# A change to a kernel

A Trainium2 kernel in raw Bass. Each change is traced through the code before it is run; then its result is given, and at the end why.

## The inputs

From the reference program:

~~~python
D_MODEL = 1024
BATCH = 1
SEQ = 512
DEPTH = 2
EPS = 1e-6
CONV_WIDTH = 4
N_BRANCHES = 4
BRANCH_WIDTH = D_MODEL // 2
SSM_HEADS = 8
SSM_HEAD_DIM = BRANCH_WIDTH // SSM_HEADS
SSM_GROUPS = 2
SSM_STATE = 64
SSM_CHUNK = 64
SSM_XBC = BRANCH_WIDTH + 2 * SSM_GROUPS * SSM_STATE
GDN_HEADS = 4
GDN_HEAD_DIM = BRANCH_WIDTH // GDN_HEADS
GDN_CHUNK = 64
GLA_HEADS = 4
GLA_VAL_DIM = BRANCH_WIDTH // GLA_HEADS
GLA_KEY_DIM = GLA_VAL_DIM // 2
GLA_GATE_RANK = 16
GLA_GATE_TAU = 16.0
GLA_CHUNK = 16
LRU_BLOCKS = 8
LRU_BLOCK_DIM = BRANCH_WIDTH // LRU_BLOCKS
LRU_C = 8.0
PEER_HEADS = 8
PEER_N_KEYS = 128
PEER_N_EXPERTS = PEER_N_KEYS * PEER_N_KEYS
PEER_QUERY_DIM = 256
PEER_HALF_DIM = PEER_QUERY_DIM // 2
PEER_TOPK = 16
PEER_TOKEN_BLOCK = 128
D_IN = sum(IN_SIZES)
kernel_name = "hybrid_ssd_gdn_gla_rglru_peer_adaln"
~~~

The reference program's inputs, by name, type and shape:

~~~text
x: float32 [1, 512, 1024]
c: float32 [1, 1024]
w_ada: float32 [2, 1024, 6144]
b_ada: float32 [2, 6144]
norm_mix_w: float32 [2, 1024]
norm_ffn_w: float32 [2, 1024]
w_in: float32 [2, 1024, 10016]
ssm_conv_w: float32 [2, 4, 768]
ssm_conv_b: float32 [2, 768]
ssm_dt_bias: float32 [2, 8]
ssm_a_log: float32 [2, 8]
ssm_d: float32 [2, 8]
ssm_norm_w: float32 [2, 512]
gdn_conv_w: float32 [2, 4, 1536]
gdn_a_log: float32 [2, 4]
gdn_dt_bias: float32 [2, 4]
gdn_norm_w: float32 [2, 128]
gla_w_gate: float32 [2, 16, 256]
gla_b_gate: float32 [2, 256]
gla_norm_w: float32 [2, 128]
lru_conv_w: float32 [2, 4, 512]
lru_conv_b: float32 [2, 512]
lru_w_a: float32 [2, 8, 64, 64]
lru_b_a: float32 [2, 512]
lru_w_x: float32 [2, 8, 64, 64]
lru_b_x: float32 [2, 512]
lru_lambda: float32 [2, 512]
w_branch: float32 [2, 4, 512, 1024]
w_out: float32 [2, 1024, 1024]
peer_w_q: float32 [2, 1024, 2048]
peer_sub_keys: float32 [2, 8, 2, 128, 128]
peer_u: float32 [2, 16384, 1024]
peer_v: float32 [2, 16384, 1024]
final_norm_w: float32 [1024]
~~~

## The kernel

This version passes the check below. Parts that the changes do not touch are left out, as marked.

~~~python
from contextlib import ExitStack
import numpy as np
# ... lines 3 to 8 stand in the diff
AX = mybir.AxisListType
P = 128
DEPTH, D, T = 2, 1024, 512
KD = D // P
NC = T // P
WIDTH = D // 2
NW = WIDTH // P
EPS = 1e-6
SSM_H, SSM_P, SSM_G = 8, 64, 2
GDN_H, GLA_H, GLA_K = 4, 4, 64
NHEAD = SSM_H + GDN_H
GLA_TAU, LRU_C = 16.0, 8.0
RANK = 16
# ... lines 22 to 27 stand in the diff
N_ZT, N_MERGE = 16, 32
SMALL = 32
_V = [("b_ada", 48), ("nmix", 8), ("nffn", 8), ("taps", N_CONV * 4), ("cbias", N_CONV), ("gla_b", 2),
      ("lru_ba", 4), ("lru_bx", 4), ("lru_lam", 4), ("ssm_d", 4), ("ssm_nw", 4), ("gdn_nw", 1),
      ("gla_nw", 1), ("dt_bias", NHEAD), ("a_log", NHEAD)]
V, NV = {}, 0
for _n, _w in _V:
    V[_n] = (NV, NV + _w)
    NV += _w
LEVELS = [2, 4, 8, 16, 32, 64]
CONSTS = ["ident", "ones", "tri", "neg", "iota", "lv1"] + [f"lv{s}" for s in LEVELS]
# ... lines 39 to 46 stand in the diff
    c[:, 0:P] = np.eye(P)
    c[:, C_OFF["ones"]:][:, :P] = 1
    c[:, C_OFF["tri"]:][:, :P] = j <= i
    c[:, C_OFF["neg"]:][:, :P] = np.where(j <= i, 0, -1e30)
    c[:, C_OFF["iota"]:][:, :P] = i
    for s in [1] + LEVELS:
# ... lines 53 to 59 stand in the diff
    return c, sel.reshape(rows, rows * P)
def build(nc, a, out, debug=None):
    debug = debug or {}
    made, names, numbers = {}, [], []
    def S(name):
        if name not in made:
            made[name] = nc.alloc_semaphore(name, num=numbers.pop(0)) if numbers else nc.alloc_semaphore(name)
        return made[name]
    def clear_since(before):
        done = [n for n in made if n not in before]
        nums = sorted(made[n].num for n in done)
        assert nums == list(range(nums[0], nums[0] + len(nums)))
        nc.all_engine_barrier(sems_to_clear=range(nums[0], nums[-1] + 1))
        for n in done:
            nc.release_semaphore(made.pop(n))
# ... lines 75 to 81 stand in the diff
            names.append(name)
            return stack.enter_context(nc.sbuf_tensor(f"{name}_{len(names)}", shape, dt))
        bank = [ctx.enter_context(nc.psum_tensor(f"bank{i}", [P, T], F32)) for i in range(8)]
        xT = sb(ctx, "xT", [P, KD, T])
        cst = sb(ctx, "cst", [P, NCONST])
# ... lines 87 to 89 left out
        mod = sb(ctx, "mod", [P, 6 * KD])
        gain = sb(ctx, "gain", [P, 2 * KD])
# ... lines 92 to 94 left out
        def v(name, i=0, n=None):
            lo, hi = V[name]
            return vec[:, lo + i:(lo + i + n) if n else hi]
        eps = cst[:, C_EPS:C_EPS + 1]
        zero = cst[:, C_EPS + 1:C_EPS + 2]
        with nc.Block() as block:
            @block.sync
            def _(sp):
                for dst, src in ((xT[:], a["x"]), (cst[:], a["consts"]), (cact[:], a["c"]), (fnw[:], a["fnw"])):
                    sp.dma_start(dst, src).then_inc(S("start_loaded"), 16)
            @block.scalar
            def _(act):
# ... lines 107 to 113 stand in the diff
                def _(act):
                    for k in range(KD):
                        nc.scalar.activation(hT[:, k, :], xT[:, k, :], ACT.Square, bias=zero).then_inc(sq, 1)
                    act.wait_ge(mm, 1)
                    nc.scalar.activation(rinv[:], bank[0][:], ACT.Sqrt, bias=eps, scale=1.0 / D).then_inc(rt, 1)
                    for k in range(KD):
                        act.wait_ge(nm, k + 1)
                        if shift is None:
                            nc.scalar.activation(hT[:, k, :], hT[:, k, :], ACT.Identity, bias=zero,
                                                 scale=g[:, k:k + 1]).then_inc(dn, 1)
                        else:
                            nc.scalar.activation(hT[:, k, :], hT[:, k, :], ACT.Identity, bias=shift[:, k:k + 1],
                                                 scale=g[:, k:k + 1]).then_inc(dn, 1)
                    act.wait_ge(dn, KD)
                @block.tensor
                def _(pe):
                    for k in range(KD):
                        pe.wait_ge(sq, k + 1)
                        last = nc.tensor.matmul(bank[0][:], C("ones"), hT[:, k, :], start=k == 0, stop=k == KD - 1)
                    last.then_inc(mm, 1)
                @block.vector
                def _(dve):
                    dve.wait_ge(rt, 1)
                    nc.vector.reciprocal(rinv[:], rinv[:]).then_inc(rc, 1)
# ... lines 138 to 143 stand in the diff
                t = a[name]
                dims = " ".join(f"d{i}" for i in range(len(t.shape)))
                rest = dims[3:]
                return t[bass.ds(layer, 1)].rearrange(f"{dims} -> (d0 {rest.split(' ')[0]}) {' '.join(rest.split(' ')[1:])}")
            with ExitStack() as ph, nc.Block() as block:
# ... lines 149 to 151 left out
                def _(sp):
                    sp.sem_inc(S("ada_free"), 2)
                    sp.dma_start(vec[:], lay("vecs")).then_inc(S("vec_loaded"), 16)
# ... lines 155 to 161 left out
                def _(pe):
                    pe.sem_inc(S("ada_bank_free"), 2)
# ... lines 164 to 173 left out
                def _(dve):
                    dve.wait_ge(S("vec_loaded"), 16)
                    with dve.Fori(0, 6) as i:
                        for u in range(2):
                            dve.wait_ge(S("ada_mm"), 2 * i + u + 1)
                            nc.vector.tensor_tensor(mod[:, bass.ds(8 * i + 4 * u, 4)], bank[u][:, 0:4],
                                                    vec[:, bass.ds(8 * i + 4 * u, 4)], ALU.add).then_inc(S("ada_bank_free"), 1)
                            dve.wait_ge(S("ada_bank_free"), 2 * i + u + 3)
                            dve.sem_inc(S("ada_free"), 1)
                    for n, (sc, w) in enumerate(((1, "nmix"), (4, "nffn"))):
                        nc.vector.scalar_tensor_tensor(gain[:, n * KD:(n + 1) * KD], mod[:, sc * KD:(sc + 1) * KD], 1.0,
                                                       v(w), ALU.add, ALU.mult).then_inc(S("gain_done"), 1)
                    dve.wait_ge(S("gain_done"), 2)
            mix = ExitStack()
            hT = sb(mix, "hT", [P, KD, T])
# ... lines 189 to 194 left out
            with ExitStack() as ph, nc.Block() as block:
# ... lines 196 to 201 left out
                def _(sp):
                    sp.sem_inc(S("wc_free"), 2)
                    sp.sem_inc(S("wz_free"), 1)
                    sp.dma_start(wsm[:], lay("w_small")).then_inc(S("wsm_loaded"), 16)
# ... lines 206 to 278 left out
                def _(dve):
# ... lines 280 to 283 left out
                    first, bias = V["taps"][0], V["cbias"][0]
# ... lines 285 to 321 left out
                def _(sp):
                    sp.dma_start(sel[:], a["sel"]).then_inc(S("sel_loaded"), 16)
                    sp.wait_ge(S("sel_loaded"), 16)
# ... lines 325 to 456 left out
                    def _(pe):
                        pe.wait_ge(S(f"{tag}_normed"), NC)
                        for m in range(NW):
                            for c in range(NC):
                                last = nc.tensor.transpose(bank[m][:, c * P:(c + 1) * P], o[:, c, m * P:(m + 1) * P], C("ident"))
                            last.then_inc(S(f"{tag}_yt"), 1)
            clear_since(outside)
            with ExitStack() as ssd:
# ... lines 465 to 468 left out
                with ExitStack() as ph, nc.Block() as block:
# ... lines 470 to 478 left out
                    half = [slice(g * SSM_P, (g + 1) * SSM_P) for g in range(SSM_G)]
# ... lines 480 to 618 left out
                    def _(pe):
                        for n in range(8):
                            pe.wait_ge(S("qk_sq"), n + 1)
                            if n >= 2:
                                pe.wait_ge(S("qk_root"), n - 1)
                            nc.tensor.matmul(bank[n % 2][:], C("ones"), sq[n % 2][:], start=True, stop=True).then_inc(S("qk_ss"), 1)
# ... lines 625 to 654 left out
                    def _(act):
                        act_dt(act)
                        for h in range(GDN_H):
                            act.wait_ge(S("gdn_x1t"), h + 1)
                            nc.scalar.activation(X[:, h, :], bank[h][:], ACT.Copy).then_inc(S("gdn_x"), 1)
                        act.wait_ge(S("gdn_x"), GDN_H)
# ... lines 661 to 707 left out
                    def _(act):
                        for n in range(N_LV):
                            for h in range(GDN_H):
                                act.wait_ge(S("inv_y_mm"), GDN_H * n + h + 1)
                                if n:
                                    act.wait_ge(S("inv_x_mm"), GDN_H * (n - 1) + h + 1)
                                nc.scalar.activation(Y[:, h, :], bank[h][:], ACT.Copy).then_inc(S("inv_y"), 1)
# ... lines 715 to 856 left out
                    def _(pool):
                        nc.gpsimd.memset(gs[:], 0.0).then_inc(S("gla_zero"), 1)
                    @block.sync
                    def _(sp):
                        sp.dma_start(wg[:], lay("w_gate")).then_inc(S("wg_loaded"), 16)
# ... lines 862 to 976 left out
            with ExitStack() as ph, nc.Block() as block:
                wl = sb(ph, "wl", [P, 2, NW, P])
# ... lines 979 to 984 left out
                def _(pool):
                    nc.gpsimd.memset(wl[:], 0.0).then_inc(S("wl_zero"), 1)
                @block.sync
                def _(sp):
                    sp.wait_ge(S("wl_zero"), 1)
                    w = lay("w_lru")
                    for g in range(2):
                        for half in range(2):
                            r = slice(64 * half, 64 * half + 64)
                            sp.dma_start(wl[r, g, :, r], w[half, :, g]).then_inc(S("wl_loaded"), 16)
                @block.tensor
                def _(pe):
                    pe.wait_ge(S("wl_loaded"), 64)
                    for g in range(2):
                        for m in range(NW):
                            nc.tensor.matmul(bank[4 * g + m][:], wl[:, g, m, :], x4[:, m, :], start=True, stop=True).then_inc(S("lru_mm"), 1)
# ... lines 1001 to 1047 left out
            with ExitStack() as ph, nc.Block() as block:
# ... lines 1049 to 1052 left out
                acc = sb(ph, "acc", [P, T])
# ... lines 1054 to 1071 left out
                def _(pe):
                    pe.sem_inc(S("mg_bank_free"), 2)
# ... lines 1074 to 1085 left out
                    pe.sem_inc(S("out_bank_free"), 2)
# ... lines 1087 to 1094 left out
                def _(act):
                    act.sem_inc(S("sig_free"), 2)
                    with act.Fori(0, KD) as i:
                        for b in range(4):
                            u = b % 2
                            act.wait_ge(S("mg_mm"), 8 * i + 2 * b + 1)
                            act.wait_ge(S("sig_free"), 4 * i + b + 1)
                            nc.scalar.activation(sg[u][:], bank[u][:], ACT.Sigmoid, bias=zero).then_inc(S("sig_done"), 1)
                @block.vector
                def _(dve):
                    with dve.Fori(0, KD) as i:
                        for b in range(4):
# ... lines 1107 to 1109 left out
                            dst = acc[:] if b == 0 else mg[u][:]
                            nc.vector.tensor_tensor(dst, sg[u][:], bank[2 + u][:], ALU.mult).then_inc(S("mg_prod"), 1)
                            dve.wait_ge(S("mg_prod"), 4 * i + b + 1)
                            dve.sem_inc(S("mg_bank_free"), 1)
                            dve.sem_inc(S("sig_free"), 1)
                            dve.sem_inc(S("wm_free"), 1)
                            if b in (1, 2):
                                if b == 2:
                                    dve.wait_ge(S("mg_sum"), 2 * i + 1)
                                nc.vector.tensor_tensor(acc[:], acc[:], mg[u][:], ALU.add).then_inc(S("mg_sum"), 1)
                            if b == 3:
                                dve.wait_ge(S("mg_sum"), 2 * i + 2)
                                nc.vector.tensor_tensor(row(merged, i), acc[:], mg[u][:], ALU.add).then_inc(S("merged"), 1)
                                dve.wait_ge(S("merged"), i + 1)
                    with dve.Fori(0, KD // 2) as i:
                        for u in range(2):
                            dve.wait_ge(S("out_mm"), 2 * i + u + 1)
                            xt = row(xT, 2 * i + u)
                            nc.vector.scalar_tensor_tensor(xt, bank[4 + u][:], mod[:, bass.ds(2 * KD + 2 * i + u, 1)], xt, ALU.mult, ALU.add
                                                           ).then_inc(S("x_mixed"), 1)
                            dve.wait_ge(S("x_mixed"), 2 * i + u + 1)
                            dve.sem_inc(S("out_bank_free"), 1)
                            dve.sem_inc(S("wm_free"), 1)
# ... lines 1133 to 1146 stand in the diff
                    sp.sem_inc(S("wq_free"), 2)
                    sp.dma_start(keys[:], lay("keys")).then_inc(S("keys_loaded"), 16)
                    with sp.Fori(0, QT // 2) as i:
                        for u in range(2):
                            sp.wait_ge(S("wq_free"), 2 * i + u + 1)
# ... lines 1152 to 1176 stand in the diff
                    qs = sb(ph, "qs", [P, QT, P])
                    s = sb(ph, "s", [P, QT, KEYS])
                    top = sb(ph, "top", [P, QT, TOPK])
                    idx = sb(ph, "idx", [P, QT, TOPK], U32)
                    idf = sb(ph, "idf", [P, QT, TOPK])
# ... lines 1182 to 1185 left out
                    pf = sb(ph, "pf", [P, 2, PEER_H, TOPK])
                    chosen = sb(ph, "chosen", [P, 3, NHK])
# ... lines 1188 to 1238 stand in the diff
                            for m in range(n):
                                if tag == "key" and m % 4 == 0:
                                    dve.wait_ge(S("s_done"), m // 4 + 1)
# ... lines 1242 to 1256 left out
                        nc.vector.tensor_tensor(cand[:].rearrange("p h (k j) -> p h k j", k=TOPK), top[:, 0:QT:2, :].unsqueeze(3).to_broadcast(four),
                                                top[:, 1:QT:2, :].unsqueeze(2).to_broadcast(four), ALU.add).then_inc(S("cand_done"), 1)
# ... lines 1259 to 1265 left out
                        nc.vector.tensor_tensor(best[:], best[:], ssum[:].unsqueeze(2).to_broadcast(sh), ALU.subtract).then_inc(S("soft_x"), 1)
# ... lines 1267 to 1269 left out
                        nc.vector.tensor_reduce(ssum[:], best[:], AX.X, ALU.add).then_inc(S("soft_m"), 1)
# ... lines 1271 to 1277 left out
                        for n in range(2):
# ... lines 1279 to 1283 left out
                            nc.vector.tensor_tensor(eq, eq, idf[:, n:QT:2, :].unsqueeze(2).to_broadcast(four), ALU.mult).then_inc(S("pick"), 1)
# ... lines 1285 to 1288 left out
                        dve.sem_inc(S("hot_free"), 2)
                        with dve.Fori(0, P // 8) as i:
                            for w in range(2):
                                dve.wait_ge(S("g_bank_free"), 2 * i + w + 1)
                                for q in range(4):
                                    t = bass.ds(8 * i + 4 * w + q, 1)
                                    nc.vector.tensor_scalar(hot[:, 4 * w + q, 0, :], C("iota"), slots[:, 1, t], slots[:, 0, t],
                                                            ALU.is_equal, ALU.mult)
                                    last = nc.vector.tensor_scalar(hot[:, 4 * w + q, 1, :], C("iota"), slots[:, 2, t], None, ALU.is_equal)
# ... lines 1298 to 1378 stand in the diff
                    dve.wait_ge(S("x_ffn"), KD)
            peer.close()
            clear_since(outside)
        with ExitStack() as ph:
            hT = sb(ph, "yT", [P, KD, T])
            norm(hT, "nfin", fnw)
            with nc.Block() as block:
                @block.sync
                def _(sp):
                    sp.dma_start(out, hT[:]).then_inc(S("out_stored"), 16)
                    sp.wait_ge(S("out_stored"), 16)
def _tiles(w):
    L, d, n = w.shape
# ... lines 1392 to 1396 left out
def layout(i):
    L, B = DEPTH, WIDTH
# ... lines 1399 to 1413 left out
    return {
# ... lines 1415 to 1422 left out
        "w_merge": _tiles(merge).reshape(L, N_MERGE, P, KD * P),
        "w_gate": i["gla_w_gate"],
        "w_lru": np.stack([i["lru_w_a"], i["lru_w_x"]], 1).reshape(L, 2, 4, 2, 64, 64).transpose(0, 3, 4, 1, 2, 5),
        "w_branch": i["w_branch"].reshape(L, 4, NW, P, KD, P).transpose(0, 4, 1, 3, 2, 5).reshape(L, N_MERGE, P, NW * P),
# ... lines 1427 to 1433 stand in the diff
    import concourse.bacc as bacc
    from concourse.bass_utils import run_bass_kernel_spmd as run
# ... lines 1436 to 1444 left out
~~~

## The check

Each version is built for the chip and then run in the instruction-level simulator with its race detector on. The run must end, and the outputs must be finite and agree with the reference within bounds. A version can fail by a data race, a semaphore race, a deadlock, NaN or inf, wrong values, a read of memory that it has not written, or a refusal by the build. The simulator fills memory that was never written with NaN and refuses most reads of bytes that still belong to an earlier tile.

## Change 1, to the kernel above

~~~diff
--- before.py
+++ after.py
@@ -3,6 +3,7 @@
 import concourse.bass as bass
 from concourse import mybir
 F32 = mybir.dt.float32
+FR = mybir.dt.float32r
 U32 = mybir.dt.uint32
 ALU = mybir.AluOpType
 ACT = mybir.ActivationFunctionType
@@ -22,6 +23,11 @@
 PEER_H, KEYS, TOPK = 8, 128, 16
 NHK = PEER_H * TOPK
 QT = PEER_H * 2
+GT = 32
+NT = 4
+HEAD = KEYS // 2
+HT = HEAD // NC
+HPRE = HT // 2
 XBC, QKV, LRUX, GQK, LRUG = 6, 12, 4, 4, 4
 T_SSM, T_GDN, T_LRUX, T_GLAQ, T_LRUG = 0, 6, 18, 22, 26
 N_SILU, N_CONV, N_CH = 18, 22, 30
@@ -39,8 +45,7 @@
 C_OFF = {n: i * P for i, n in enumerate(CONSTS)}
 C_RESET = len(CONSTS) * P
 C_EPS = C_RESET + T
-C_J16 = C_EPS + 2
-NCONST = C_J16 + 256
+NCONST = C_EPS + 2
 def constants():
     j, i = np.arange(P)[:, None], np.arange(P)[None, :]
     c = np.zeros((P, NCONST), np.float32)
@@ -53,7 +58,6 @@
         c[:, C_OFF[f"lv{s}"]:][:, :P] = (i // (2 * s) == j // (2 * s)) & (i // s % 2 == 1) & (j // s % 2 == 0)
     c[:, C_RESET:C_RESET + T] = np.arange(T) % P != 0
     c[:, C_EPS] = EPS
-    c[:, C_J16:] = np.arange(256) % 16
     rows = 16
     sel = np.zeros((rows, rows, P), np.float32)
     sel[np.arange(rows), np.arange(rows)] = 1
@@ -75,7 +79,8 @@
         numbers[:] = sorted(numbers + nums)
     def row(t, i):
         return t[:, bass.ds(i, 1), :].rearrange("p a n -> p (a n)")
-    g_dram = nc.dram_tensor("routing", (P, KEYS, T), F32, kind="Internal").ap()
+    g_dram = nc.dram_tensor("routing", (P, T // GT, KEYS, GT), F32, kind="Internal").ap()
+    hid_dram = nc.dram_tensor("hidden", (HEAD, P, T), F32, kind="Internal").ap()
     ctx = ExitStack()
     with ctx:
         def sb(stack, name, shape, dt=F32):
@@ -107,7 +112,11 @@
                 act.wait_ge(S("start_loaded"), 64)
                 nc.scalar.activation(cact[:], cact[:], ACT.Silu, bias=zero).then_inc(S("c_silu"), 1)
                 act.wait_ge(S("c_silu"), 1)
-        def norm(hT, tag, g=None, shift=None):
+        def mm3(dst, w, x, start, stop):
+            nc.tensor.matmul(dst, w[0], x[0], start=start, stop=False)
+            nc.tensor.matmul(dst, w[0], x[1], start=False, stop=False)
+            return nc.tensor.matmul(dst, w[1], x[0], start=False, stop=stop)
+        def norm(hT, tag, g=None, shift=None, split=None):
             sq, ss, mm, rt, rc, nm, dn = (S(f"{tag}_{x}") for x in ("sq", "ss", "mm", "root", "rinv", "scaled", "done"))
             with nc.Block() as block:
                 @block.scalar
@@ -138,6 +147,15 @@
                     dve.wait_ge(rc, 1)
                     for k in range(KD):
                         nc.vector.tensor_tensor(hT[:, k, :], xT[:, k, :], rinv[:], ALU.mult).then_inc(nm, 1)
+                    if split:
+                        hi, lo = split
+                        for k in range(KD):
+                            dve.wait_ge(dn, k + 1)
+                            nc.vector.tensor_copy(hi[:, k, :], hT[:, k, :]).then_inc(S(f"{tag}_hi"), 1)
+                            dve.wait_ge(S(f"{tag}_hi"), k + 1)
+                            nc.vector.tensor_tensor(lo[:, k, :], hT[:, k, :], hi[:, k, :].bitcast(F32), ALU.subtract
+                                                    ).then_inc(S(f"{tag}_lo"), 1)
+                        dve.wait_ge(S(f"{tag}_lo"), KD)
         with nc.Fori(0, DEPTH) as layer:
             outside = set(made)
             def lay(name):
@@ -1133,14 +1151,17 @@
             mix.close()
             clear_since(outside)
             peer = ExitStack()
-            hT = sb(peer, "h2T", [P, KD, T])
-            norm(hT, "nffn", gain[:, KD:2 * KD], mod[:, 3 * KD:4 * KD])
+            h_hi, h_lo = sb(peer, "h2_hi", [P, KD, T], FR), sb(peer, "h2_lo", [P, KD, T], FR)
+            with ExitStack() as raw_h:
+                norm(sb(raw_h, "h2T", [P, KD, T]), "nffn", gain[:, KD:2 * KD], mod[:, 3 * KD:4 * KD], (h_hi, h_lo))
             route = ExitStack()
             qT = sb(route, "qT", [P, QT, T])
             keys = sb(route, "keys", [P, QT, KEYS])
-            stage = sb(route, "stage", [P, KEYS, P])
+            stage = sb(route, "stage", [P, 2, KEYS, GT])
             with ExitStack() as ph, nc.Block() as block:
                 wq = [sb(ph, f"wq{u}", [P, KD, P]) for u in range(2)]
+                wh = [sb(ph, f"wq_hi{u}", [P, KD, P], FR) for u in range(2)]
+                wl = [sb(ph, f"wq_lo{u}", [P, KD, P], FR) for u in range(2)]
                 w_q = lay("w_q")
                 @block.sync
                 def _(sp):
@@ -1152,25 +1173,43 @@
                             sp.dma_start(wq[u][:].rearrange("p k n -> p (k n)"),
                                          w_q[bass.ds(2 * i + u, 1)].rearrange("g p n -> (g p) n")).then_inc(S(f"wq_loaded{u}"), 16)
                     sp.wait_ge(S("keys_loaded"), 16)
-                    sp.sem_inc(S("stage_free"), 16)
+                    sp.sem_inc(S("stage_stored"), 32)
+                    sp.sem_inc(S("hid_stored"), 32)
+                @block.scalar
+                def _(act):
+                    act.sem_inc(S("wq_split_free"), 2)
+                    with act.Fori(0, QT // 2) as i:
+                        for u in range(2):
+                            act.wait_ge(S(f"wq_loaded{u}"), 16 * i + 16)
+                            act.wait_ge(S("wq_split_free"), 2 * i + u + 1)
+                            nc.scalar.activation(wh[u][:], wq[u][:], ACT.Copy).then_inc(S("wq_hi"), 1)
+                @block.gpsimd
+                def _(pool):
+                    with pool.Fori(0, QT // 2) as i:
+                        for u in range(2):
+                            pool.wait_ge(S("wq_hi"), 2 * i + u + 1)
+                            nc.gpsimd.tensor_tensor(wl[u][:], wq[u][:], wh[u][:].bitcast(F32), ALU.subtract).then_inc(S("wq_lo"), 1)
+                            pool.wait_ge(S("wq_lo"), 2 * i + u + 1)
+                            pool.sem_inc(S("wq_free"), 1)
                 @block.tensor
                 def _(pe):
                     pe.sem_inc(S("q_bank_free"), 2)
                     with pe.Fori(0, QT // 2) as i:
                         for u in range(2):
-                            pe.wait_ge(S(f"wq_loaded{u}"), 16 * i + 16)
+                            pe.wait_ge(S("wq_lo"), 2 * i + u + 1)
                             pe.wait_ge(S("q_bank_free"), 2 * i + u + 1)
                             for k in range(KD):
-                                last = nc.tensor.matmul(bank[u][:], wq[u][:, k, :], hT[:, k, :], start=k == 0, stop=k == KD - 1)
+                                last = mm3(bank[u][:], (wh[u][:, k, :], wl[u][:, k, :]), (h_hi[:, k, :], h_lo[:, k, :]),
+                                           k == 0, k == KD - 1)
                             last.then_inc(S("q_mm"), 1)
-                @block.scalar
-                def _(act):
-                    with act.Fori(0, QT // 2) as i:
-                        for u in range(2):
-                            act.wait_ge(S("q_mm"), 2 * i + u + 1)
-                            nc.scalar.activation(row(qT, 2 * i + u), bank[u][:], ACT.Copy).then_inc(S("q_bank_free"), 1)
-                            act.wait_ge(S("q_bank_free"), 2 * i + u + 3)
-                            act.sem_inc(S("wq_free"), 1)
+                @block.vector
+                def _(dve):
+                    with dve.Fori(0, QT // 2) as i:
+                        for u in range(2):
+                            dve.wait_ge(S("q_mm"), 2 * i + u + 1)
+                            dve.sem_inc(S("wq_split_free"), 1)
+                            nc.vector.tensor_copy(row(qT, 2 * i + u), bank[u][:]).then_inc(S("q_bank_free"), 1)
+                    dve.wait_ge(S("q_bank_free"), QT + 2)
             with nc.Fori(0, NC) as tt:
                 before = set(made)
                 with ExitStack() as ph, nc.Block() as block:
@@ -1188,51 +1227,116 @@
                     ssum = sb(ph, "ssum", [P, PEER_H])
                     slots = sb(ph, "slots", [P, 3, P])
                     hot = sb(ph, "hot", [P, 8, 2, P])
+                    ub = [sb(ph, f"ub{u}", [P, KD, P]) for u in range(2)]
+                    u_hi = [sb(ph, f"u_hi{u}", [P, KD, P], FR) for u in range(2)]
+                    u_lo = [sb(ph, f"u_lo{u}", [P, KD, P], FR) for u in range(2)]
+                    hid = [sb(ph, f"hid{u}", [P, T]) for u in range(2)]
+                    hbank = (bank[5], bank[3])
+                    u_d = lay("u")
                     eq = s[:].rearrange("p a n -> p (a n)").rearrange("p (h k j) -> p h k j", h=PEER_H, k=TOPK)
                     four = [P, PEER_H, TOPK, TOPK]
                     NEG = -3.0e38
                     @block.tensor
                     def _(pe):
+                        def hidden(e, u, ks):
+                            if ks[0] == 0:
+                                pe.wait_ge(S("u_lo"), e + 1)
+                                pe.wait_ge(S("hid_bank_free"), e + 1)
+                            for k in ks:
+                                last = mm3(hbank[u][:], (u_hi[u][:, k, :], u_lo[u][:, k, :]), (h_hi[:, k, :], h_lo[:, k, :]),
+                                           k == 0, k == KD - 1)
+                            if ks[-1] == KD - 1:
+                                last.then_inc(S("hid_mm"), 1)
+                        pe.sem_inc(S("hid_bank_free"), 2)
                         pe.wait_ge(S("qs_done"), 1)
                         for n in range(QT):
                             last = nc.tensor.matmul(bank[n // 4][:, n % 4 * P:(n % 4 + 1) * P], qs[:, n, :], keys[:, n, :],
                                                     start=True, stop=True)
                             if n % 4 == 3:
                                 last.then_inc(S("s_mm"), 1)
+                        pe.wait_ge(S("s_done"), 4)
+                        with pe.Fori(0, HPRE // 2) as i:
+                            for u in range(2):
+                                hidden(2 * i + u, u, range(KD))
                         for n in range(3):
                             pe.wait_ge(S("chosen_done"), n + 1)
                             last = nc.tensor.transpose(bank[4][:, n * P:(n + 1) * P], chosen[:, n, :], C("ident"))
                         last.then_inc(S("slots_t"), 1)
                         pe.sem_inc(S("g_bank_free"), 2)
-                        with pe.Fori(0, P // 8) as i:
-                            for w in range(2):
-                                pe.wait_ge(S("hot_ready"), 2 * i + w + 1)
-                                pe.wait_ge(S("g_bank_free"), 2 * i + w + 1)
-                                for q in range(4):
-                                    last = nc.tensor.matmul(bank[6 + w][:, q * P:(q + 1) * P], hot[:, 4 * w + q, 0, :], hot[:, 4 * w + q, 1, :],
+                        with pe.Fori(0, P // GT) as j:
+                            for q in range(GT // 4):
+                                pe.wait_ge(S("hot_ready"), GT // 4 * j + q + 1)
+                                pe.wait_ge(S("g_bank_free"), GT // 4 * j + q + 1)
+                                for n in range(4):
+                                    r = 4 * (q % 2) + n
+                                    last = nc.tensor.matmul(bank[6 + q % 2][:, n * P:(n + 1) * P], hot[:, r, 0, :], hot[:, r, 1, :],
                                                             start=True, stop=True)
                                 last.then_inc(S("g_mm"), 1)
+                                hidden(HPRE + 2 * j + q // 4, q // 4, range(q % 4 * 2, q % 4 * 2 + 2))
                     @block.scalar
                     def _(act):
+                        def u_high(e, u):
+                            act.wait_ge(S(f"u_loaded{u}"), 16 * (e // 2) + 16)
+                            nc.scalar.activation(u_hi[u][:], ub[u][:], ACT.Copy).then_inc(S("u_hi"), 1)
+                        def gelu(e, u):
+                            act.wait_ge(S("hid_mm"), e + 1)
+                            act.wait_ge(S("hid_stored"), 16 * HT * tt + 16 * e + 16)
+                            nc.scalar.activation(hid[u][:], hbank[u][:], ACT.Gelu_apprx_tanh, bias=zero).then_inc(S("hid_bank_free"), 1)
+                        def store(e, u):
+                            act.wait_ge(S("hid_bank_free"), e + 3)
+                            act.dma_start(hid_dram[bass.ds(HT * tt + e, 1)].rearrange("g p t -> (g p) t"), hid[u][:]
+                                          ).then_inc(S("hid_stored"), 16)
                         nc.scalar.activation(qs[:], qT[:, :, bass.ds(tt * P, P)], ACT.Copy).then_inc(S("qs_done"), 1)
                         for b in range(4):
                             act.wait_ge(S("s_mm"), b + 1)
                             nc.scalar.activation(s[:, 4 * b:4 * b + 4, :].rearrange("p a n -> p (a n)"), bank[b][:], ACT.Copy
                                                  ).then_inc(S("s_done"), 1)
+                        for e in range(2):
+                            u_high(e, e % 2)
+                        for e in range(HPRE):
+                            gelu(e, e % 2)
+                            u_high(e + 2, e % 2)
+                            store(e, e % 2)
                         act.wait_ge(S("soft_x"), 1)
                         nc.scalar.activation(best[:], best[:], ACT.Exp, bias=zero).then_inc(S("soft_e"), 1)
                         act.wait_ge(S("slots_t"), 1)
                         nc.scalar.activation(slots[:].rearrange("p a n -> p (a n)"), bank[4][:, 0:3 * P], ACT.Copy).then_inc(S("slots_done"), 1)
-                        act.wait_ge(S("stage_free"), 16 * tt + 16)
-                        with act.Fori(0, P // 8) as i:
-                            for w in range(2):
-                                act.wait_ge(S("g_mm"), 2 * i + w + 1)
-                                nc.scalar.activation(stage[:, :, bass.ds(8 * i + 4 * w, 4)],
-                                                     bank[6 + w][:].rearrange("p (q n) -> p n q", q=4), ACT.Copy).then_inc(S("g_bank_free"), 1)
+                        for j in range(P // GT):
+                            act.wait_ge(S("stage_stored"), 16 * P // GT * tt + 16 * j + 16)
+                            for q in range(GT // 4):
+                                act.wait_ge(S("g_mm"), GT // 4 * j + q + 1)
+                                nc.scalar.activation(stage[:, j % 2, :, 4 * q:4 * q + 4],
+                                                     bank[6 + q % 2][:].rearrange("p (q n) -> p n q", q=4), ACT.Copy).then_inc(S("g_bank_free"), 1)
+                                if q % 4 == 3:
+                                    e = HPRE + 2 * j + q // 4
+                                    gelu(e, e % 2)
+                                    if e + 2 < HT:
+                                        u_high(e + 2, e % 2)
+                                    store(e, e % 2)
+                    @block.gpsimd
+                    def _(pool):
+                        with pool.Fori(0, HT // 2) as i:
+                            for u in range(2):
+                                pool.wait_ge(S("u_hi"), 2 * i + u + 1)
+                                nc.gpsimd.tensor_tensor(u_lo[u][:], ub[u][:], u_hi[u][:].bitcast(F32), ALU.subtract).then_inc(S("u_lo"), 1)
+                                pool.wait_ge(S("u_lo"), 2 * i + u + 1)
+                                pool.sem_inc(S("u_free"), 1)
                     @block.sync
                     def _(sp):
-                        sp.wait_ge(S("g_bank_free"), P // 4 + 2)
-                        sp.dma_start(g_dram[:, :, bass.ds(tt * P, P)], stage[:]).then_inc(S("stage_free"), 16)
+                        def load(e, u):
+                            sp.wait_ge(S("u_free"), e + 1)
+                            sp.dma_start(ub[u][:].rearrange("p k n -> p (k n)"),
+                                         u_d[bass.ds(HT * tt + e, 1)].rearrange("g p n -> (g p) n")).then_inc(S(f"u_loaded{u}"), 16)
+                        sp.sem_inc(S("u_free"), 2)
+                        with sp.Fori(0, HPRE // 2 + 2) as i:
+                            for u in range(2):
+                                load(2 * i + u, u)
+                        for j in range(P // GT):
+                            sp.wait_ge(S("g_bank_free"), GT // 4 * (j + 1) + 2)
+                            sp.dma_start(g_dram[:, bass.ds(P // GT * tt + j, 1)].rearrange("p b e t -> p (b e t)"),
+                                         stage[:, j % 2].rearrange("p e t -> p (e t)")).then_inc(S("stage_stored"), 16)
+                            for e in range(HPRE + 4 + 2 * j, min(HPRE + 6 + 2 * j, HT)):
+                                load(e, e % 2)
                     @block.vector
                     def _(dve):
                         def top16(src, n, vals, where, tag):
@@ -1298,81 +1402,206 @@
                                 last.then_inc(S("hot_ready"), 1)
                 clear_since(before)
             route.close()
-            NT = 4
+            turns, v_d = HEAD // NT, a["v"][bass.ds(layer, 1)].rearrange("l i g n -> (l i) g n")
+            acc = sb(peer, "acc", [P, KD, T])
+            def values(dve, n, w, g, a_hi, a_lo):
+                w = w.rearrange("p (b t) -> p b t", t=GT)
+                a_hi, a_lo = (x.rearrange("p (b t) -> p b t", t=GT) for x in (a_hi, a_lo))
+                nc.vector.tensor_tensor(w, w, g, ALU.mult).then_inc(S("act_prod"), 1)
+                dve.wait_ge(S("act_prod"), n + 1)
+                nc.vector.tensor_copy(a_hi, w).then_inc(S("act_hi"), 1)
+                dve.wait_ge(S("act_hi"), n + 1)
+                nc.vector.tensor_tensor(a_lo, w, a_hi.bitcast(F32), ALU.subtract).then_inc(S("act_lo"), 1)
+            before = set(made)
+            with ExitStack() as ph, nc.Block() as block:
+                vb = sb(ph, "vb", [P, NT, D])
+                v_hi = [sb(ph, f"v_hi{u}", [P, NT, D], FR) for u in range(2)]
+                v_lo = [sb(ph, f"v_lo{u}", [P, NT, D], FR) for u in range(2)]
+                gb = sb(ph, "gb", [P, T // GT, NT, GT])
+                hb = sb(ph, "hb", [P, NT, T])
+                a_hi = [sb(ph, f"a_hi{u}", [P, NT, T], FR) for u in range(2)]
+                a_lo = [sb(ph, f"a_lo{u}", [P, NT, T], FR) for u in range(2)]
+                @block.sync
+                def _(sp):
+                    for name in ("v_free", "in_free"):
+                        sp.sem_inc(S(name), 1)
+                    sp.wait_ge(S("stage_stored"), 16 * T // GT + 32)
+                    sp.wait_ge(S("hid_stored"), 16 * HEAD + 32)
+                    sp.sem_inc(S("stores_done"), 1)
+                    with sp.Fori(0, turns) as i:
+                        sp.wait_ge(S("v_free"), i + 1)
+                        sp.dma_start(vb[:].rearrange("p a n -> p (a n)"), v_d[:, bass.ds(i, 1), :].rearrange("p g n -> p (g n)")
+                                     ).then_inc(S("v_loaded"), 16)
+                        sp.wait_ge(S("in_free"), i + 1)
+                        sp.dma_start(gb[:], g_dram[:, :, bass.ds(NT * i, NT), :]).then_inc(S("in_loaded"), 16)
+                        sp.dma_start(hb[:], hid_dram[bass.ds(NT * i, NT)].rearrange("g p t -> p g t")).then_inc(S("in_loaded"), 16)
+                @block.scalar
+                def _(act):
+                    act.sem_inc(S("v_split_free"), 2)
+                    with act.Fori(0, turns // 2) as i:
+                        for u in range(2):
+                            act.wait_ge(S("v_loaded"), 16 * (2 * i + u) + 16)
+                            act.wait_ge(S("v_split_free"), 2 * i + u + 1)
+                            for e in range(NT):
+                                nc.scalar.activation(v_hi[u][:, e, :], vb[:, e, :], ACT.Copy).then_inc(S("v_hi"), 1)
+                @block.tensor
+                def _(pe):
+                    pe.sem_inc(S("acc_bank_free"), KD)
+                    with pe.Fori(0, turns // 2) as i:
+                        for u in range(2):
+                            n = 2 * i + u
+                            for half in range(2):
+                                for e in range(NT):
+                                    if half == 0:
+                                        pe.wait_ge(S("v_lo"), NT * n + e + 1)
+                                        pe.wait_ge(S("act_lo"), NT * n + e + 1)
+                                    for m in range(4):
+                                        d = 4 * half + m
+                                        if e == 0:
+                                            pe.wait_ge(S("acc_bank_free"), KD * n + d + 1)
+                                        dd = slice(d * P, (d + 1) * P)
+                                        last = mm3(bank[d][:], (v_hi[u][:, e, dd], v_lo[u][:, e, dd]), (a_hi[u][:, e, :], a_lo[u][:, e, :]),
+                                                   e == 0, e == NT - 1)
+                                        if e == NT - 1:
+                                            last.then_inc(S("out_tile"), 1)
+                @block.vector
+                def _(dve):
+                    def prepare(n, u):
+                        for e in range(NT):
+                            dve.wait_ge(S("v_hi"), NT * n + e + 1)
+                            nc.vector.tensor_tensor(v_lo[u][:, e, :], vb[:, e, :], v_hi[u][:, e, :].bitcast(F32), ALU.subtract
+                                                    ).then_inc(S("v_lo"), 1)
+                        dve.wait_ge(S("v_lo"), NT * n + NT)
+                        dve.sem_inc(S("v_free"), 1)
+                        dve.wait_ge(S("in_loaded"), 32 * n + 32)
+                        for e in range(NT):
+                            values(dve, NT * n + e, hb[:, e, :], gb[:, :, e, :], a_hi[u][:, e, :], a_lo[u][:, e, :])
+                        dve.wait_ge(S("act_lo"), NT * n + NT)
+                        dve.sem_inc(S("in_free"), 1)
+                    def add(n):
+                        for d in range(KD):
+                            dve.wait_ge(S("out_tile"), KD * n + d + 1)
+                            if d == KD - 1:
+                                dve.sem_inc(S("v_split_free"), 1)
+                            nc.vector.tensor_tensor(acc[:, d, :], acc[:, d, :], bank[d][:], ALU.add).then_inc(S("acc_bank_free"), 1)
+                        dve.wait_ge(S("acc_bank_free"), KD * (n + 2))
+                    dve.wait_ge(S("stores_done"), 1)
+                    nc.vector.memset(acc[:], 0.0).then_inc(S("acc_zero"), 1)
+                    dve.wait_ge(S("acc_zero"), 1)
+                    prepare(0, 0)
+                    with dve.Fori(0, turns // 2 - 1) as i:
+                        prepare(2 * i + 1, 1)
+                        add(2 * i)
+                        prepare(2 * i + 2, 0)
+                        add(2 * i + 1)
+                    prepare(turns - 1, 1)
+                    add(turns - 2)
+                    add(turns - 1)
+            clear_since(before)
             with ExitStack() as ph, nc.Block() as block:
                 ub = sb(ph, "ub", [P, NT, KD, P])
                 vb = sb(ph, "vb", [P, NT, D])
-                gb = sb(ph, "gb", [P, NT, T])
-                act_w = sb(ph, "act_w", [P, NT, T])
-                acc = sb(ph, "acc", [P, KD, T])
-                u_d, v_d = lay("u"), a["v"][bass.ds(layer, 1)].rearrange("l i g n -> (l i) g n")
-                turns = KEYS // NT
+                u_hi, u_lo = sb(ph, "u_hi", [P, NT, KD, P], FR), sb(ph, "u_lo", [P, NT, KD, P], FR)
+                v_hi, v_lo = sb(ph, "v_hi", [P, NT, D], FR), sb(ph, "v_lo", [P, NT, D], FR)
+                gb = sb(ph, "gb", [P, T // GT, NT, GT])
+                act_w = sb(ph, "act_w", [P, 2, T])
+                a_hi, a_lo = sb(ph, "a_hi", [P, NT, T], FR), sb(ph, "a_lo", [P, NT, T], FR)
+                u_d = lay("u")
                 @block.sync
                 def _(sp):
                     for name in ("u_free", "v_free", "gb_free"):
                         sp.sem_inc(S(name), 1)
-                    sp.wait_ge(S("stage_free"), 16 * (NC + 1))
                     with sp.Fori(0, turns) as i:
                         sp.wait_ge(S("u_free"), i + 1)
-                        sp.dma_start(ub[:].rearrange("p a k n -> p (a k n)"), u_d[bass.ds(i, 1)].rearrange("g p n -> (g p) n")
+                        sp.dma_start(ub[:].rearrange("p a k n -> p a (k n)"), u_d[bass.ds(HEAD + NT * i, NT)].rearrange("g p n -> p g n")
                                      ).then_inc(S("u_loaded"), 16)
+                        sp.wait_ge(S("v_free"), i + 1)
+                        sp.dma_start(vb[:].rearrange("p a n -> p (a n)"), v_d[:, bass.ds(turns + i, 1), :].rearrange("p g n -> p (g n)")
+                                     ).then_inc(S("v_loaded"), 16)
                         sp.wait_ge(S("gb_free"), i + 1)
-                        sp.dma_start(gb[:], g_dram[:, bass.ds(NT * i, NT), :]).then_inc(S("gb_loaded"), 16)
-                        sp.wait_ge(S("v_free"), i + 1)
-                        sp.dma_start(vb[:].rearrange("p a n -> p (a n)"), v_d[:, bass.ds(i, 1), :].rearrange("p g n -> p (g n)")
-                                     ).then_inc(S("v_loaded"), 16)
+                        sp.dma_start(gb[:], g_dram[:, :, bass.ds(HEAD + NT * i, NT), :]).then_inc(S("gb_loaded"), 16)
                 @block.tensor
                 def _(pe):
                     pe.sem_inc(S("hid_bank_free"), 2)
                     pe.sem_inc(S("acc_bank_free"), 4)
                     with pe.Fori(0, turns) as i:
-                        pe.wait_ge(S("u_loaded"), 16 * i + 16)
                         for e in range(NT):
+                            pe.wait_ge(S("u_lo"), NT * i + e + 1)
                             pe.wait_ge(S("hid_bank_free"), NT * i + e + 1)
                             for k in range(KD):
-                                last = nc.tensor.matmul(bank[e % 2][:], ub[:, e, k, :], hT[:, k, :], start=k == 0, stop=k == KD - 1)
+                                last = mm3(bank[e % 2][:], (u_hi[:, e, k, :], u_lo[:, e, k, :]), (h_hi[:, k, :], h_lo[:, k, :]),
+                                           k == 0, k == KD - 1)
                             last.then_inc(S("hid_mm"), 1)
-                        pe.wait_ge(S("v_loaded"), 16 * i + 16)
                         for half in range(2):
                             for e in range(NT):
                                 if half == 0:
-                                    pe.wait_ge(S("act_ready"), NT * i + e + 1)
+                                    pe.wait_ge(S("v_lo"), NT * i + e + 1)
+                                    pe.wait_ge(S("act_lo"), NT * i + e + 1)
                                 for m in range(4):
                                     d = 4 * half + m
                                     if e == 0:
                                         pe.wait_ge(S("acc_bank_free"), KD * i + d + 1)
-                                    last = nc.tensor.matmul(bank[2 + m][:], vb[:, e, d * P:(d + 1) * P], act_w[:, e, :],
-                                                            start=e == 0, stop=e == NT - 1)
+                                    dd = slice(d * P, (d + 1) * P)
+                                    last = mm3(bank[2 + m][:], (v_hi[:, e, dd], v_lo[:, e, dd]), (a_hi[:, e, :], a_lo[:, e, :]),
+                                               e == 0, e == NT - 1)
                                     if e == NT - 1:
                                         last.then_inc(S("out_tile"), 1)
                 @block.scalar
                 def _(act):
-                    act.sem_inc(S("act_free"), 1)
-                    with act.Fori(0, turns) as i:
-                        act.wait_ge(S("act_free"), i + 1)
+                    def u_high(i):
+                        act.wait_ge(S("u_loaded"), 16 * i + 16)
+                        for e in range(NT):
+                            nc.scalar.activation(u_hi[:, e], ub[:, e], ACT.Copy).then_inc(S("u_hi"), 1)
+                    def turn(i, last=False):
+                        act.wait_ge(S("v_loaded"), 16 * i + 16)
+                        act.wait_ge(S("v_split_free"), i + 1)
+                        for e in range(NT):
+                            nc.scalar.activation(v_hi[:, e, :], vb[:, e, :], ACT.Copy).then_inc(S("v_hi"), 1)
                         for e in range(NT):
                             act.wait_ge(S("hid_mm"), NT * i + e + 1)
-                            nc.scalar.activation(act_w[:, e, :], bank[e % 2][:], ACT.Gelu_apprx_tanh, bias=zero).then_inc(S("hid_bank_free"), 1)
-                        act.wait_ge(S("hid_bank_free"), NT * i + NT + 2)
-                        act.sem_inc(S("u_free"), 1)
+                            act.wait_ge(S("act_free"), NT * i + e + 1)
+                            nc.scalar.activation(act_w[:, e % 2, :], bank[e % 2][:], ACT.Gelu_apprx_tanh, bias=zero).then_inc(S("hid_bank_free"), 1)
+                        if not last:
+                            u_high(i + 1)
+                    act.sem_inc(S("v_split_free"), 1)
+                    u_high(0)
+                    with act.Fori(0, turns - 1) as i:
+                        turn(i)
+                    turn(turns - 1, True)
                 @block.vector
                 def _(dve):
-                    dve.wait_ge(S("stage_free"), 16 * (NC + 1))
-                    nc.vector.memset(acc[:], 0.0).then_inc(S("acc_zero"), 1)
-                    dve.wait_ge(S("acc_zero"), 1)
-                    with dve.Fori(0, turns) as i:
+                    def u_low(i):
+                        for e in range(NT):
+                            dve.wait_ge(S("u_hi"), NT * i + e + 1)
+                            nc.vector.tensor_tensor(u_lo[:, e], ub[:, e], u_hi[:, e].bitcast(F32), ALU.subtract).then_inc(S("u_lo"), 1)
+                        dve.wait_ge(S("u_lo"), NT * i + NT)
+                        dve.sem_inc(S("u_free"), 1)
+                    def turn(i, last=False):
+                        for e in range(NT):
+                            dve.wait_ge(S("v_hi"), NT * i + e + 1)
+                            nc.vector.tensor_tensor(v_lo[:, e, :], vb[:, e, :], v_hi[:, e, :].bitcast(F32), ALU.subtract).then_inc(S("v_lo"), 1)
+                        dve.wait_ge(S("v_lo"), NT * i + NT)
+                        dve.sem_inc(S("v_free"), 1)
                         dve.wait_ge(S("gb_loaded"), 16 * i + 16)
                         for e in range(NT):
                             dve.wait_ge(S("hid_bank_free"), NT * i + e + 3)
-                            nc.vector.tensor_tensor(act_w[:, e, :], act_w[:, e, :], gb[:, e, :], ALU.mult).then_inc(S("act_ready"), 1)
-                        dve.wait_ge(S("act_ready"), NT * i + NT)
+                            values(dve, NT * i + e, act_w[:, e % 2, :], gb[:, :, e, :], a_hi[:, e, :], a_lo[:, e, :])
+                            dve.wait_ge(S("act_lo"), NT * i + e + 1)
+                            dve.sem_inc(S("act_free"), 1)
                         dve.sem_inc(S("gb_free"), 1)
+                        if not last:
+                            u_low(i + 1)
                         for d in range(KD):
                             dve.wait_ge(S("out_tile"), KD * i + d + 1)
+                            if d == KD - 1:
+                                dve.sem_inc(S("v_split_free"), 1)
                             nc.vector.tensor_tensor(acc[:, d, :], acc[:, d, :], bank[2 + d % 4][:], ALU.add).then_inc(S("acc_bank_free"), 1)
                         dve.wait_ge(S("acc_bank_free"), KD * i + KD + 4)
-                        dve.sem_inc(S("v_free"), 1)
-                        dve.sem_inc(S("act_free"), 1)
+                    dve.sem_inc(S("act_free"), 2)
+                    u_low(0)
+                    with dve.Fori(0, turns - 1) as i:
+                        turn(i)
+                    turn(turns - 1, True)
                     for d in range(KD):
                         nc.vector.scalar_tensor_tensor(xT[:, d, :], acc[:, d, :], mod[:, 5 * KD + d:5 * KD + d + 1], xT[:, d, :],
                                                        ALU.mult, ALU.add).then_inc(S("x_ffn"), 1)
@@ -1427,7 +1656,7 @@
         "w_out": _tiles(i["w_out"]).reshape(L, KD, P, KD * P),
         "w_q": _tiles(i["peer_w_q"]).reshape(L, QT, P, KD * P),
         "keys": i["peer_sub_keys"].reshape(L, QT, KEYS, P).transpose(0, 3, 1, 2),
-        "u": i["peer_u"].reshape(L, KEYS, KEYS // 4, 4, KD, P).transpose(0, 2, 5, 3, 4, 1).reshape(L, KEYS // 4, P, 4 * KD * P),
+        "u": i["peer_u"].reshape(L, KEYS, KEYS, KD, P).transpose(0, 2, 4, 3, 1).reshape(L, KEYS, P, KD * P),
         "v": i["peer_v"].reshape(L, KEYS, KEYS // 4, 4 * D),
     }
 def kernel(**inputs):
~~~

### Trace

1. Hunks in order.
   - Names FR, GT=32, NT=4, HEAD=64, HT=16, HPRE=8 appear. C_J16 goes, and NCONST falls to 2050.
   - `g_dram` becomes (P,16,128,32), and `hid_dram` (64,P,512) is new.
   - `mm3` is added, and `norm` gains a split into `h_hi`/`h_lo`.
   - The query block gets `wh`/`wl`. ACT rounds, Pool subtracts and DVE evacuates banks 0/1. `stage_stored` and `hid_stored` start at 32.
   - The tt block adds `ub`, `u_hi`, `u_lo`, `hid`, banks 5 and 3, a double `stage`, Pool work and ACT stores.
   - A new block consumes keys 0..63 with banks 0..7. The old block now covers keys 64..127.
   - Host `u` becomes one matrix per key.

2. Is C_J16 still used? No printed line uses it; some of the top-k lines are left out and are not guessed at.

3. Space, first new value block.
   - Persistent: xT 16384, cst 8200, vec 222*4=888, mod 192, gain 64, small vectors about 64, and rinv 2048, giving about 27840.
   - Peer: h_hi and h_lo 32768, acc 16384.
   - Block: vb 16384, v_hi and v_lo 65536, gb 8192, hb 8192, a_hi and a_lo 32768, together 131072.
   - The total is 208064 against about 208 KiB (the Trainium skill's SBUF page: 224 KiB less 16 KiB of scratch). It fits by about 4,700 bytes, with small unseen allocations a residual doubt.
   - The tt block: 27840+32768+73728 (qT, keys, stage)+60448 visible = 194784. That leaves about 18,000 for four unseen lines, where `cand` takes 8192.

4. Norm split. DVE waits `dn` k+1, writes hi, waits `_hi` k+1, then writes lo. It ends on `dve.wait_ge(S(f"{tag}_lo"), KD)`. `h2T` closes after the block, and `qT` may take its bytes afterwards.

5. Are the FR operands legal? Each matmul operand is written by ACT, Pool or DVE with an FR output. The bitcast to F32 is only for the subtraction. Pool reads SBUF only. `mm3` drops lo*lo, a second-order term. `start` falls on the first of three matmuls at k==0 and `stop` on the last at k==7.

6. Query block, group n. ACT writes wh[u] after `wq_split_free` n+1. The initial 2 plus n-1 increments mean q_mm of group n-2 is seen. Pool's wl follows `wq_hi`. `wq_free` rises after `wq_lo`, so neither reader remains. For n=0, 1, 15 the counts are 1, 2, 16. Bank reuse waits `q_bank_free` n+1. DVE's last wait is 18=QT+2.

7. PSUM in tt. Scores fill banks 0..3, and PE waits `s_done` 4 before bank 3 becomes a hidden bank. Bank 4 holds slots, and banks 6/7 hold the g groups. Hidden e uses bank 5 or 3. In the interleaved loop ks are 0-1, 2-3, 4-5, 6-7, with g matmuls between them in other banks. A start clears only its own bank, so the open sum survives.

8. Do the loads deadlock? SP loads e=0..11. load(11) needs `u_free` 12, so Pool must be done with e=9, and ACT splits 9 after gelu(7). At j=0, ACT splits 10 and 11, both loaded. After `g_bank_free` 10, SP loads 12 and 13. At j=1 ACT splits 12 and 13, then SP loads 14 and 15. At j=3, e+2=16 is skipped. PE's prephase needs nothing from DVE, so `soft_x` and `chosen_done` still come. No cycle appears.

9. `u_hi` reuse: u_high(e+2) follows gelu(e), which waits `hid_mm` e+1. PE had waited `u_lo` e+1, so Pool had read too. `u_loaded{u}` has one load in flight per name, because load(e+2) waits for Pool to finish e.

10. Routing layout. Group 8j+q covers tokens 32j+4q. The `hot` slot 4*(q%2)+n matches DVE's 4*w+q. `stage[:, j%2, :, 4*q:4*q+4]` receives key-major data. Block 4tt+j lands in `g_dram`. The host `u` order (j, p, kd, i) gives the same matrix as before, and hidden key HT*tt+e covers 0..63.

11. Store semaphores. With n=16tt+e, gelu executes `act.wait_ge(S("hid_stored"), 16 * HT * tt + 16 * e + 16)` before overwriting hid[n%2]. Starting at 32, that asks for 32+16(n-1), meant as stores 0..n-2 complete. What is in flight at that time?
   - For e=2, tt=0 the wait is 48, meant as store 0.
   - `store(0)` is issued after gelu(0) and `store(1)` after gelu(1), both before this wait, and nothing waits for store 0 before store 1 goes out.
   - Both increment `hid_stored`. The DMA page of the Trainium skill says each engine finishes separately, and two DMAs in flight sharing one semaphore can fill each other's count.
   - Eight increments of each store reach 48 while hid[0] is still being read by store 0. So different increments can meet this wait, and the overwrite is unordered with the earlier store.

12. Is `stage_stored` the same? With n=4tt+j, the wait is 16n+16. At j=2 it is 48. SP issues stores 0 and 1 without waiting on `stage_stored` between them, so this may repeat the fault. At j=0 of tt=1 the wait is 80. By contrast, `wq_loaded{u}` and `u_loaded{u}` carry one name per slot.

13. Do the final counts repair it? `stage_stored` 16*16+32=288 and `hid_stored` 1056 equal all the increments, so they are full waits. They protect the DRAM reads and the reused bytes through `stores_done` and `v_loaded`. They do not order the in-loop overwrites.

14. First value block. For turn n, ACT needs `v_split_free` n+1, given by add(n-2). DVE order is prepare 0, prepare 1, add 0, prepare 2, add 1, ..., prepare 15, add 14, add 15. a_hi[u] is rewritten after its `out_tile`. `acc_bank_free` starts at 8, and turn n tile d waits 8n+d+1. `in_loaded` waits 32n+32 with both loads counted and the next pair held by `in_free`, so that shared name is sound.

15. Second value block. u_hi is rewritten after the fourth `hid_mm`. act_w slots wait `act_free` 4i+e+1 from 2. Accumulation banks start at 4 and d waits 8i+d+1, the evacuation of four tiles before. SP runs u, v, gb: u(i+1) needs gb(i), freed by turn i-1. Counts match at i=0, 7, 15.

16. Weighing. Legality, layout, space and progress close on the printed lines. What remains is the wait on `hid_stored`, met first at e=2 of the first tile, and perhaps a twin on `stage_stored`. Values may well come out right under one timing. The forecast is a semaphore race report, the residual doubt being whether the checker orders the stores of one queue.

Verdict before the run: it fails with a semaphore race (chance of passing: 42 in 100).

### Result

The version failed with a semaphore race.

~~~text
SemaphoreRace: Activation (I-4152) waits for semaphore $116 hid_stored >= 48, which can be met by Activation (I-4132) (incremented it to 48) and also by Activation (I-4147) (incremented it to 64): on hardware the wait may pass after either.
~~~

## Trying a fix

Step 11 found this fault. The reported wait for `hid_stored` >= 48 is gelu(2) at `tt` = 0; the increments to 48 and 64 belong to stores 0 and 1. Step 12 suspects a twin, `stage_stored`. One semaphore per buffer slot, kept across `tt`, separates the counts.

~~~diff
--- before.py
+++ after.py
@@ -1174,6 +1174,7 @@
                                          w_q[bass.ds(2 * i + u, 1)].rearrange("g p n -> (g p) n")).then_inc(S(f"wq_loaded{u}"), 16)
                     sp.wait_ge(S("keys_loaded"), 16)
-                    sp.sem_inc(S("stage_stored"), 32)
-                    sp.sem_inc(S("hid_stored"), 32)
+                    for u in range(2):
+                        sp.sem_inc(S(f"stage_stored{u}"), 16)
+                        sp.sem_inc(S(f"hid_stored{u}"), 16)
                 @block.scalar
                 def _(act):
@@ -1281,10 +1282,10 @@
                         def gelu(e, u):
                             act.wait_ge(S("hid_mm"), e + 1)
-                            act.wait_ge(S("hid_stored"), 16 * HT * tt + 16 * e + 16)
+                            act.wait_ge(S(f"hid_stored{u}"), 8 * HT * tt + 16 * (e // 2) + 16)
                             nc.scalar.activation(hid[u][:], hbank[u][:], ACT.Gelu_apprx_tanh, bias=zero).then_inc(S("hid_bank_free"), 1)
                         def store(e, u):
                             act.wait_ge(S("hid_bank_free"), e + 3)
                             act.dma_start(hid_dram[bass.ds(HT * tt + e, 1)].rearrange("g p t -> (g p) t"), hid[u][:]
-                                          ).then_inc(S("hid_stored"), 16)
+                                          ).then_inc(S(f"hid_stored{u}"), 16)
                         nc.scalar.activation(qs[:], qT[:, :, bass.ds(tt * P, P)], ACT.Copy).then_inc(S("qs_done"), 1)
                         for b in range(4):
@@ -1303,5 +1304,5 @@
                         nc.scalar.activation(slots[:].rearrange("p a n -> p (a n)"), bank[4][:, 0:3 * P], ACT.Copy).then_inc(S("slots_done"), 1)
                         for j in range(P // GT):
-                            act.wait_ge(S("stage_stored"), 16 * P // GT * tt + 16 * j + 16)
+                            act.wait_ge(S(f"stage_stored{j % 2}"), 8 * P // GT * tt + 16 * (j // 2) + 16)
                             for q in range(GT // 4):
                                 act.wait_ge(S("g_mm"), GT // 4 * j + q + 1)
@@ -1335,5 +1336,5 @@
                             sp.wait_ge(S("g_bank_free"), GT // 4 * (j + 1) + 2)
                             sp.dma_start(g_dram[:, bass.ds(P // GT * tt + j, 1)].rearrange("p b e t -> p (b e t)"),
-                                         stage[:, j % 2].rearrange("p e t -> p (e t)")).then_inc(S("stage_stored"), 16)
+                                         stage[:, j % 2].rearrange("p e t -> p (e t)")).then_inc(S(f"stage_stored{j % 2}"), 16)
                             for e in range(HPRE + 4 + 2 * j, min(HPRE + 6 + 2 * j, HT)):
                                 load(e, e % 2)
@@ -1426,6 +1427,7 @@
                     for name in ("v_free", "in_free"):
                         sp.sem_inc(S(name), 1)
-                    sp.wait_ge(S("stage_stored"), 16 * T // GT + 32)
-                    sp.wait_ge(S("hid_stored"), 16 * HEAD + 32)
+                    for u in range(2):
+                        sp.wait_ge(S(f"stage_stored{u}"), 8 * T // GT + 16)
+                        sp.wait_ge(S(f"hid_stored{u}"), 8 * HEAD + 16)
                     sp.sem_inc(S("stores_done"), 1)
                     with sp.Fori(0, turns) as i:
~~~

Each slot's next store now follows a wait for its previous one, so every name has one store in flight. A hidden slot gets 8 stores per `tt` and ends at 528; a stage slot gets 2 and ends at 144. Both match the final waits. Two more semaphores are made before `before`, so the in-loop clears spare them, and no bytes are added. The remaining risk is a later fault or the float32r values, unseen until now. Chance of passing: 79 in 100.

The patched version passed the check.

The run confirms that separate counts per slot remove the reported race and that no later fault shows in the simulator; the patched version was not run on a chip. The patch cures the fault and adds no more order than needed: stores of opposite slots may still overlap, so no part of the change is given up. The `stage_stored` hunks were not tested alone, so the run does not prove them separately.

## Why change 1 failed

The rule that decides the case is that an intermediate count on a semaphore shared by two DMAs in flight does not show which of them has finished. It comes from the message, and the Trainium skill's DMA page gives the ground: the engines of a DMA finish independently.

Before the change, `stage` was one buffer. ACT waited `stage_free` 16*tt+16 before refilling it, a count that took in all the stores issued so far. The hidden store did not exist.

A chip would be exposed too: the GELU could overwrite `hid[0]` while store 0 still reads it, sending wrong hidden values to `hid_dram` (not run).

The trace in hindsight. Step 11 decided it. Recounted, these numbers hold: 208064 bytes in step 3, `load(11)` against `u_free` 12 in step 8, 48 and 80 in step 12, 288 and 1056 in step 13.

The first result settles step 16's doubt: the checker does not take the increments of these two stores of one queue on `hid_stored` as ordered. The patched version keeps every buffer shape and passed, so step 3's residual doubt about space is settled as well, and so are legality and progress under the check. Step 12's shared `stage_stored` count is absent from the patched version. Step 2 left the hidden top-k lines open, and step 3 the unprinted allocations.

To carry over. When several DMAs increment one semaphore, as those of two buffer slots do here, check whether a later one can be issued before an earlier one has completed; if it can, an intermediate count on that name does not show which of them has finished.
